# A change to a kernel

A Trainium2 kernel in raw Bass. Each change is traced through the code before it is run; then its result is given, and at the end why.

## The inputs

From the reference program:

~~~python
D_MODEL = 1024
BATCH = 1
SEQ = 512
DEPTH = 1
N_ATT_HEADS = 8
HEAD_DIM = 64
ATT_WIDTH = N_ATT_HEADS * HEAD_DIM
Q_BLOCK = 128
CONV_WIDTH = 512
CONV_K = 3
N_GROUPS = 4
EXPERTS_PER_GROUP = 4
N_EXPERTS = N_GROUPS * EXPERTS_PER_GROUP
TOP_K_IN_GROUP = 2
D_EXPERT = 256
PLE_DIM = 256
EPS = 1e-6
NEG_INF = -1e30
PROJ_SIZES = (ATT_WIDTH, ATT_WIDTH, ATT_WIDTH, N_ATT_HEADS,
              CONV_WIDTH, CONV_WIDTH, CONV_WIDTH, D_MODEL, D_MODEL)
PROJ_WIDTH = 3 * ATT_WIDTH + N_ATT_HEADS + 3 * CONV_WIDTH + 2 * D_MODEL
GRID_W = 64
CTX_LEN = 256
RET_HEADS = 8
RET_QK_DIM = 64
RET_V_DIM = 128
RET_QK_WIDTH = RET_HEADS * RET_QK_DIM
RET_V_WIDTH = RET_HEADS * RET_V_DIM
CHUNK = 128
ROPE_BASE = 10000.0
FOURIER_GROUPS = 4
FOURIER_GROUP_DIM = 128
FOURIER_WIDTH = FOURIER_GROUPS * FOURIER_GROUP_DIM
Q_OFF = 0
K_OFF = Q_OFF + RET_QK_WIDTH
V_OFF = K_OFF + RET_QK_WIDTH
G_OFF = V_OFF + RET_V_WIDTH
F_OFF = G_OFF + RET_V_WIDTH
IN_COLS = F_OFF + FOURIER_WIDTH
def setup_inputs(seed=0):
    out = dict(first_inputs(seed))
    for name, value in second_inputs(seed + 1).items():
        if name != "x":
            out[name + "_2"] = value
    return out
def setup_inputs(seed=0):
    import zlib
    import numpy as np
    out = dict(_drawn_inputs(seed))
    spreads = {}
    factors = {'q_norm_g': 4.123,
     'k_norm_g': 5.447,
     'b_rg': 6.3,
     'b_re': 7.76,
     'ple_norm_g': 6.836,
     'b_mod_2': 6.312,
     'norm1_w_2': 6.115,
     'b_branch_gate_2': 39.984,
     'norm2_w_2': 4.328,
     'conv_b_2': 8.0}
    for name, (base, spread) in spreads.items():
        noise = np.random.default_rng([zlib.crc32(name.encode()), seed]).standard_normal(out[name].shape)
        drawn = base * np.exp(spread * noise) if base else spread * noise
        out[name] = __import__('jax').numpy.asarray(drawn.astype(out[name].dtype))
    for name, factor in factors.items():
        out[name] = (out[name] * factor).astype(out[name].dtype)
    return out
~~~

## The kernel

This version passes the check below. Parts that the changes do not touch are left out, as marked.

~~~python
from contextlib import ExitStack
import numpy as np
import concourse.bass as bass
from concourse import mybir
F32 = mybir.dt.float32
F32R = mybir.dt.float32r
I32 = mybir.dt.int32
ALU = mybir.AluOpType
ACT = mybir.ActivationFunctionType
AX = mybir.AxisListType
P = 128
T = 512
D = 1024
KC = D // P
NT = T // P
# ... lines 16 to 24 left out
GROUPS, PER_GROUP = 4, 4
EXPERTS = GROUPS * PER_GROUP
ROUTE = GROUPS + EXPERTS
# ... lines 28 to 53 left out
N_ATT, N_MOE, N_PLE, N_RET, N_FFN, N_OUT = range(6)
# ... lines 55 to 60 left out
TOP = 2
PAIRS = TOP * T
EXTRA = PAIRS // P - 1
SLOTS = EXPERTS + EXTRA
STEPS = SLOTS
UNITS = 3 * STEPS
NOWHERE = 4096
RC_U = 0
RC_PLACE = RC_U + P
RC_TIE = RC_PLACE + P
RC_CODE = RC_TIE + 16
RC_LEVEL = RC_CODE + 2 * TOP * NT
RC_FULL = RC_LEVEL + 3
RC_HOME = RC_FULL + 3
RC_OWN = RC_HOME + EXPERTS
RC_SLOT = RC_OWN + EXPERTS
RC_AWAY = RC_SLOT + SLOTS
RC_UPTO = RC_AWAY + 2 * SLOTS
RC_COLS = RC_UPTO + EXTRA
def shape_constants():
# ... lines 81 to 95 left out
    to = np.concatenate([t[0::2], t[1::2]])
# ... lines 97 to 102 left out
    four, expert = np.arange(4), np.arange(EXPERTS)
# ... lines 104 to 106 left out
    tail = np.concatenate([P * np.arange(1, 4), P * np.arange(1, 4), EXPERTS - 1 - expert, expert, np.arange(SLOTS),
                           np.full(2 * SLOTS, NOWHERE / P), np.arange(EXTRA)])
# ... lines 109 to 122 left out
def build(nc, a, const, out):
    scratch_c = nc.dram_tensor("scratch_c", [HEADS, T], F32, kind="Internal").ap()
    h_rows = nc.dram_tensor("h_rows", [T, D], F32, kind="Internal").ap()
    y_rows = nc.dram_tensor("y_rows", [PAIRS, D], F32, kind="Internal").ap()
    scratch_x = nc.dram_tensor("scratch_x", [P, KC * T], F32, kind="Internal").ap()
    root = ExitStack()
    with root:
        def buffers(stack):
            def sb(name, shape, dt=F32):
                return stack.enter_context(nc.sbuf_tensor(name, shape, dt))
            return sb
        def semaphores(*names):
            return {n: root.enter_context(nc.semaphore(n)) for n in names}
        sb = buffers(root)
# ... lines 137 to 139 left out
        with ExitStack() as s:
            sb = buffers(s)
            w_hi_more = [sb(f"w_hi_more{j}", [P, 16, P], F32R) for j in range(2)]
            w_lo_more = [sb(f"w_lo_more{j}", [P, 16, P], F32R) for j in range(2)]
        sb = buffers(root)
# ... lines 145 to 160 left out
        with ExitStack() as s:
            sb = buffers(s)
# ... lines 163 to 166 left out
        with ExitStack() as s:
            fd = buffers(s)("fd", [P, 4, NT, 2 * P])
        x = buffers(root)("x", [P, KC, T])
        first = ExitStack()
        sb = buffers(first)
        d_hi = sb("d_hi", [P, KC, T], F32R)
        d_lo = sb("d_lo", [P, KC, T], F32R)
        with ExitStack() as s:
            sb = buffers(s)
# ... lines 176 to 179 left out
        with ExitStack() as gates:
            ga = buffers(gates)("ga", [P, KC, T])
            with ExitStack() as s:
                sb = buffers(s)
# ... lines 184 to 191 left out
                with ExitStack() as r:
                    c_row = buffers(r)("c_row", [HEADS, T])
# ... lines 194 to 204 left out
            with ExitStack() as s:
                sb = buffers(s)
# ... lines 207 to 209 left out
        first.close()
        moe = ExitStack()
        sb = buffers(moe)
        s_hi, s_lo = [sb("s_hi0", [P, KC, P], F32R)], [sb("s_lo0", [P, KC, P], F32R)]
        with ExitStack() as s:
            raw_first = buffers(s)("raw_first", [P, 16, P])
        s_hi.append(sb("s_hi1", [P, KC, P], F32R))
        s_lo.append(sb("s_lo1", [P, KC, P], F32R))
# ... lines 218 to 224 stand in the diff
        p_in = sb("p_in", [P, NT, PLE])
        p_hi = sb("p_hi", [P, 2, T], F32R)
        p_lo = sb("p_lo", [P, 2, T], F32R)
        last_pick = p_lo[:, 0, :]
        table = sb("table", [P, 8], I32)
        at_row = sb("at_row", [P, 2, SLOTS], I32)
        last_row = sb("last_row", [P, 1])
        comb_s = sb("comb_s", [P, SLOTS])
        pl = sb("pl", [P, KC, T])
        with ExitStack() as s:
            sb = buffers(s)
# ... lines 236 to 240 left out
        with ExitStack() as s:
            sb = buffers(s)
            y_sb = sb("y_sb", [P, D])
            act_u = sb("act_u", [P, 2, 2 * P])
            hid = sb("hid", [P, 2, 2 * P])
            g_hi = sb("g_hi", [P, 2, 2, P], F32R)
            g_lo = sb("g_lo", [P, 2, 2, P], F32R)
        sb = buffers(moe)
        h_tok = sb("h_tok", [P, NT, D])
        with ExitStack() as s:
            h32 = buffers(s)("h32", [P, KC, T])
        with ExitStack() as s:
            y_back = buffers(s)("y_back", [P, TOP, NT, D])
        raw_more = [sb(f"raw_more{j}", [P, 16, P]) for j in range(2)]
        hg = [sb(f"hg{j}", [P, D]) for j in range(2)]
        wr_raw = sb("wr_raw", [P, KC, ROUTE])
        rc = sb("rc", [P, RC_COLS])
        b_route = sb("b_route", [P, ROUTE])
        rt = sb("rt", [P, NT, ROUTE])
        versus = sb("versus", [P, NT * 5, 4, 4])
        beaten = sb("beaten", [P, NT, ROUTE])
        g_mask = sb("g_mask", [P, NT, GROUPS])
        g_exp = sb("g_exp", [P, NT, GROUPS])
        chosen = sb("chosen", [P, NT, EXPERTS])
        choice = sb("choice", [P, TOP, NT, EXPERTS])
        picked = sb("picked", [P, TOP, NT, EXPERTS])
        value = sb("value", [P, TOP, NT])
        home = sb("home", [P, TOP, NT])
        place = sb("place", [P, TOP, NT])
        slot_of = sb("slot_of", [P, TOP, NT])
        comb = sb("comb", [P, TOP, NT])
# ... lines 272 to 274 left out
        over = sb("over", [P, EXPERTS, 3])
        extra = sb("extra", [P, 1 + EXPERTS])
        ahead = sb("ahead", [P, EXPERTS])
        beyond = sb("beyond", [P, EXPERTS])
        past = sb("past", [P, TOP * NT, 3])
        tiles = sb("tiles", [P, TOP * NT])
        in_slot = sb("in_slot", [P, TOP * NT, SLOTS])
        coded = sb("coded", [P, TOP * NT, 2, SLOTS])
        passed = sb("passed", [P, EXTRA, EXPERTS - 1])
# ... lines 284 to 286 left out
        with ExitStack() as s:
            sb = buffers(s)
            hc_hi = sb("hc_hi", [P, KC, CTX], F32R)
            hc_lo = sb("hc_lo", [P, KC, CTX], F32R)
        gf = buffers(second)("gf", [P, KC, T])
        f_t = gf[:, 4:8, :]
        with ExitStack() as s:
            yr_lo = buffers(s)("yr_lo", [P, KC, T], F32R)
        yr = buffers(second)("yr", [P, KC, T])
        gr = buffers(second)("gr", [P, KC, T])
        with ExitStack() as s:
            sb = buffers(s)
# ... lines 299 to 316 left out
            step = sb("step", [P, 2, 4])
        with ExitStack() as s:
            with ExitStack() as r:
                yr_hi = buffers(r)("yr_hi", [P, KC, T], F32R)
            sb = buffers(s)
# ... lines 322 to 328 left out
        with ExitStack() as s:
            sb = buffers(s)
# ... lines 331 to 333 left out
        psum = root.enter_context(nc.psum_tensor("psum", [P, 8, T], F32))
        G = semaphores(
# ... lines 336 to 342 left out
            "pre_ready", "h_hi_ready", "h_lo_ready",
# ... lines 344 to 373 left out
        def product(pe, to, j, tile, hi, lo, k, last, n=T):
# ... lines 375 to 378 left out
        def half_slot(pe, j, half, tile_of, bank, chunks=KC, between=None):
# ... lines 380 to 399 left out
        def add_square(dve, r, c, norms=None):
# ... lines 401 to 405 left out
            else:
                dve.wait_ge(G["ss_added"], 8 * (r - 1) + c)
                dve.tensor_tensor(ss[:, :], ss[:, :], sq[:, c % 2, :], ALU.add).then_inc(G["ss_added"], 1)
# ... lines 409 to 422 left out
        def norm_hi(act, n, shift=None, between=None):
            for c in range(KC):
# ... lines 425 to 429 left out
                ins.then_inc(G["h_hi_ready"], 1)
# ... lines 431 to 437 left out
        def norm_lo(dve, n, c, shift=None):
            dve.wait_ge(G["h_hi_ready"], 8 * n + c + 1)
# ... lines 440 to 442 left out
            else:
                ins = dve.scalar_tensor_tensor(out=h_lo[:, c, :], in0=pre[:, c % 2, :], scalar=shift(c),
                                               in1=hi, op0=ALU.add, op1=ALU.subtract)
# ... lines 446 to 520 left out
        def start_vector(dve):
            dve.memset(eps[:, :], EPS).then_inc(H["t_y"], 1)
            dve.memset(u_zero, 0.0).then_inc(M["m_y_lo"], 1)
            dve.memset(ones[:, :], 1.0).then_inc(W["wm_free"], 2)
            dve.memset(silu_c[:, 0:4, :], 0.0).then_inc(W["wm_mod"], 1)
            dve.memset(silu_c[:, 4:8, :], 0.0).then_inc(W["wm_silu"], 1)
# ... lines 527 to 571 left out
        def forget_scalar(act):
# ... lines 573 to 582 left out
            act.wait_ge(W["wm_mod"], 1)
            act.wait_ge(W["wm_silu"], 1)
            act.wait_ge(S["v_copied"], 1)
            for v in range(2):
                act.activation(silu_c[:, :, v:v + 1], vec[:, V_C + 8 * v:V_C + 8 * v + 8]
                               .rearrange("p (k o) -> p k o", o=1), ACT.Silu).then_inc(W["wm_silu"], 1)
        def forget_vector(dve):
# ... lines 590 to 596 left out
            dve.tensor_tensor_scan(c_row[:, :], f_one, f_z, 0.0, ALU.mult, ALU.add).then_inc(FG["c_row"], 1)
# ... lines 598 to 607 left out
        W = semaphores("wm_silu", "wm_in0", "wm_in1", "wm_free", "wm_mod")
        def mod_load(sp, m, k):
            sp.wait_ge(W["wm_free"], 8 * m + k - 7)
            sp.dma_start(wm_raw[:, k % 2, :], a["w_mod_2"][k * P:(k + 1) * P, bass.ds(4 * T * m - 4 * T, 4 * T)])\
              .then_inc(W[f"wm_in{k % 2}"], 16)
        def mod_product(pe, m, k):
            if k == 0:
                pe.wait_ge(W["wm_silu"], 3)
                pe.wait_ge(W["wm_mod"], 3 * m - 2)
            pe.wait_ge(W[f"wm_in{k % 2}"], 64 * m + 16 * (k // 2) - 48)
# ... lines 618 to 620 left out
            done.then_inc(W["wm_free"], 1)
        def mod_copy(act, m):
            act.wait_ge(W["wm_free"], 8 * m + 2)
            act.wait_ge(M["m_qk"], 2 * m + 1)
            act.activation(mod_row[:, :], psum[:, MODS, :], ACT.Copy).then_inc(W["wm_mod"], 1)
        def mod_turn(pe, m):
            pe.wait_ge(W["wm_mod"], 3 * m - 1)
            for b in range(4):
                done = pe.transpose(psum[:, MODS, b * P:(b + 1) * P], mod_row[:, b * P:(b + 1) * P], ident)
            done.then_inc(W["wm_mod"], 1)
        def mod_bias(dve, m):
            dve.wait_ge(W["wm_mod"], 3 * m)
            block = psum[:, MODS, :].rearrange("p (b i w) -> p i b w", b=4, i=4)
            for v in range(2):
                done = dve.tensor_tensor(mod[:, bass.ds(16 * m - 16, 16), v].rearrange("p (i b) -> p i b", b=4),
                                         block[:, :, :, v],
                                         vec[:, bass.ds(V_BMOD + 16 * m - 16, 16)].rearrange("p (i b) -> p i b", b=4),
                                         ALU.add)
            done.then_inc(W["wm_mod"], 1)
# ... lines 640 to 695 left out
        def turn_y(pe, m, u):
            pe.wait_ge(M["m_y_tok"], 4 * m + u + 1)
            pe.wait_ge(M["m_y_lo"], 4 * m + u + 1)
            if isinstance(m, int):
                pe.wait_ge(W["wm_mod"], 10)
# ... lines 701 to 875 left out
        def mix_vector(dve):
            forget_vector(dve)
            def soften(m, u):
# ... lines 879 to 883 left out
                dve.scalar_tensor_tensor(out=prob[:, :, 0:n], in0=psum[:, S0:S0 + 2, 0:n], scalar=HEAD_DIM ** -0.5,
                                         in1=bias_qk[:, :, 0:n], op0=ALU.mult, op1=ALU.add).then_inc(M["m_logits"], 1)
# ... lines 886 to 927 left out
            def pair(m, rest, take_y):
# ... lines 929 to 950 left out
                for i in (1, 2):
                    dve.wait_ge(M["m_conv"], 3 * m + i)
                    dve.scalar_tensor_tensor(out=pre[:, 1, :], in0=u_pad[:, i:i + T], scalar=taps(m, i),
                                             in1=pre[:, 1, :], op0=ALU.mult, op1=ALU.add).then_inc(M["m_conv"], 1)
# ... lines 955 to 1000 left out
            def step(m, later):
                g = G_MERGE + 2 * m
                if not later:
                    rest[0]()
                pe.wait_ge(G["lo_ready"], g + 1)
                if later:
                    pe.wait_ge(MG["g_gb"], 2 * m)
                else:
                    pe.wait_ge(M["m_ga"], 8)
                for half in range(2):
                    half_slot(pe, j, half, of_pairs, half)
                    if not later:
                        rest[1 + half]()
                if later:
                    pe.wait_ge(MG["g_sum"], 2 * m)
                else:
                    rest[3]()
                    pe.wait_ge(M["m_y_lo"], 17)
                    pe.wait_ge(M["m_yc_lo"], 4)
                pe.wait_ge(G["lo_ready"], g + 2)
                for half in range(2):
                    for part in range(2):
                        for k in range(4):
                            t, c = of_pairs(half, 4 * part + k), 4 * part + k
                            to = psum[:, 4 + 2 * part + half, :]
                            pe.matmul(to, w_hi[1 - j][:, t, :], d_hi[:, c, :], start=(k == 0), stop=False)
                            pe.matmul(to, w_hi[1 - j][:, t, :], d_lo[:, c, :], start=False, stop=False)
                            done = pe.matmul(to, w_lo[1 - j][:, t, :], d_hi[:, c, :], start=False, stop=(k == 3))
                    done.then_inc(G["chunk_done"], 1)
# ... lines 1030 to 1034 left out
            def step(m, later):
                g = G_MERGE + 2 * m
                if not later:
                    rest[0]()
                split_hi(act, g + 1, 1 - j)
                for i in range(2):
                    if not later:
                        rest[1 + i]()
                    act.wait_ge(G["chunk_done"], 2 * g + i + 1)
                    if later:
                        act.wait_ge(MG["g_lo"], 2 * m + i - 1)
                    act.activation(gb[:, i, :], psum[:, i, :], ACT.Sigmoid).then_inc(MG["g_gb"], 1)
                if not later:
                    rest[3]()
                split_hi(act, g + 2, j)
                for i in range(2):
                    act.wait_ge(MG["g_sum"], 2 * m + i + 1)
                    act.activation(m_hi[:, bass.ds(2 * m + i, 1), :], gb[:, i:i + 1, :], ACT.Copy)\
                       .then_inc(MG["g_hi"], 1)
# ... lines 1054 to 1056 left out
        def merge_vector(dve, rest):
            j = G_MERGE % 2
            def step(m, later):
                g = G_MERGE + 2 * m
                if not later:
                    rest[0]()
                split_lo(dve, g + 1, 1 - j)
                if not later:
                    for left in rest[1:]:
                        left()
                split_lo(dve, g + 2, j)
                for i in range(2):
                    dve.wait_ge(G["chunk_done"], 2 * g + i + 3)
                    dve.wait_ge(MG["g_gb"], 2 * m + i + 1)
                    dve.tensor_tensor(gb[:, i, :], gb[:, i, :], psum[:, 6 + i, :], ALU.mult).then_inc(MG["g_terms"], 1)
                    dve.tensor_tensor(sq[:, i:i + 1, :], ga[:, bass.ds(2 * m + i, 1), :], psum[:, 4 + i:5 + i, :],
                                      ALU.mult).then_inc(MG["g_terms"], 1)
                    dve.wait_ge(MG["g_terms"], 4 * m + 2 * i + 2)
                    dve.tensor_tensor(gb[:, i, :], gb[:, i, :], sq[:, i, :], ALU.add).then_inc(MG["g_sum"], 1)
                    dve.wait_ge(MG["g_hi"], 2 * m + i + 1)
                    dve.tensor_tensor(m_lo[:, bass.ds(2 * m + i, 1), :], gb[:, i:i + 1, :],
                                      m_hi[:, bass.ds(2 * m + i, 1), :].bitcast(F32), ALU.subtract)\
                       .then_inc(MG["g_lo"], 1)
# ... lines 1080 to 1107 left out
        def add_vector(dve, g0, j0, r, norms, by=None, tiles=(16,) * 4, between={}):
            for s in range(4):
# ... lines 1110 to 1113 left out
                for i in range(2):
# ... lines 1115 to 1119 left out
                    if by is None:
                        ins = dve.tensor_tensor(x[:, c, :], x[:, c, :], bank, ALU.add)
                    else:
                        ins = dve.scalar_tensor_tensor(out=x[:, c, :], in0=bank, scalar=by(c), in1=x[:, c, :],
                                                       op0=ALU.mult, op1=ALU.add)
# ... lines 1125 to 1162 left out
        def embed_chunk(pe, c):
            if c == 0:
                pe.wait_ge(L["p_split"], 2)
                pe.wait_ge(G["lo_ready"], G_PLE + 1)
            if c == 3:
                pe.wait_ge(G["x_ready"], 8 * R_WO + 8)
            if c >= 5:
                pe.wait_ge(L["p_done"], c - 4)
            for k in range(2):
                done = product(pe, psum[:, EMBED_BANKS[c], :], G_PLE % 2, 8 * k + c, p_hi, p_lo, k, k == 1)
            done.then_inc(G["chunk_done"], 1) if c in (3, 7) else done.then_inc(L["p_bank"], 1)
        def copy_embedded(act, c):
            act.wait_ge(*((G["chunk_done"], 2 * G_PLE + 1 + c // 4) if c in (3, 7) else (L["p_bank"], c + 1 - c // 4)))
            act.activation(pl[:, c, :], psum[:, EMBED_BANKS[c], :], ACT.Copy).then_inc(L["p_done"], 1)
        E = semaphores("e_wr", "e_matched", "e_chain", "e_shift", "e_exp", "e_routed", "e_hot", "e_stored",
                       "e_hg0", "e_hg1", "e_in0", "e_in1", "e_in2", "e_in3", "e_whi", "e_wlo", "e_used",
                       "e_turned", "e_hi", "e_lo", "e_silu", "e_hid", "e_ycopy", "e_ystore")
        CHOSEN, PLACED, COMBINED, WEIGHED, TABLED, LAST_PICKED = 1, 2, 3, 4, 5, 6
        SCORED, RANKED, MATCHED, LISTED, SHARED = 1, 6, KC + 2, KC + 3, KC + 4
# ... lines 1182 to 1188 stand in the diff
                    eng.dma_start(wr_raw[:, :, c0:c0 + n], a[src].rearrange("(k p) n -> p k n", p=P))\
                       .then_inc(E["e_wr"], 16)
            for src, c0, n in (("b_rg", 0, GROUPS), ("b_re", GROUPS, EXPERTS)):
                eng.dma_start(b_route[:, c0:c0 + n], a[src].rearrange("(o n) -> o n", o=1).to_broadcast([P, n]))\
                   .then_inc(E["e_wr"], 16)
            eng.dma_start(rc[:, :], const["route"]).then_inc(E["e_wr"], 16)
        def route_tensor(pe):
            for c in range(3):
                embed_chunk(pe, c)
            norm_mean(pe, N_MOE)
            for c in range(3, 5):
                embed_chunk(pe, c)
            pe.wait_ge(E["e_wr"], 80)
            for c in range(KC):
                pe.wait_ge(G["pre_ready"], 8 * N_MOE + c + 1)
# ... lines 1204 to 1207 left out
            def turn_rows(c):
                if c >= 2:
                    pe.wait_ge(G["h_hi_ready"], 8 * N_MOE + c - 1)
# ... lines 1211 to 1215 left out
            pe.wait_ge(E["e_routed"], CHOSEN)
            pe.matmul(psum[:, ROUTE_BANK, RANK0:RANK0 + NT * EXPERTS], rc[:, RC_U:RC_U + P],
                      chosen[:, :, :].rearrange("p i e -> p (i e)"), start=True, stop=False)
            for i in range(NT):
                for later in range(i + 1, NT + 1):
                    c0 = RANK0 + later * EXPERTS
                    done = pe.matmul(psum[:, ROUTE_BANK, c0:c0 + EXPERTS], ones[:, :], chosen[:, i, :], start=False,
                                     stop=(i == NT - 1))
# ... lines 1224 to 1240 stand in the diff
                act.wait_ge(E["e_matched"], SCORED + c + 1 + c // 4)
                act.activation(h_tok[:, :, c * P:(c + 1) * P],
                               psum[:, 2 + c % 2, :].rearrange("p (i n) -> p i n", n=P), ACT.Copy)\
                   .then_inc(G["h_hi_ready"], 1)
            for c in range(5):
                copy_embedded(act, c)
            unit_hi(act, 0)
            for c in range(4):
                copy_rows(c)
            for n, shifted in enumerate((g_exp[:, :, :], gap[:, :])):
                act.wait_ge(E["e_shift"], n + 1)
# ... lines 1252 to 1259 stand in the diff
                dve.scalar_tensor_tensor(out=h32[:, c, :], in0=x[:, c, :], scalar=vec[:, V_FFN_G + c:V_FFN_G + c + 1],
                                         in1=rstd[:, :], op0=ALU.mult, op1=ALU.mult).then_inc(G["pre_ready"], 1)
            unit_lo(dve, 0)
            n = [0]
            def step(ins):
                n[0] += 1
                ins.then_inc(E["e_chain"], 1)
                dve.wait_ge(E["e_chain"], n[0])
# ... lines 1268 to 1271 left out
            def const_row(col, w):
                return rc[:, col:col + w]
# ... lines 1274 to 1279 left out
            step(dve.tensor_tensor(rt[:, :, :], psum[:, ROUTE_BANK, 0:P].rearrange("p (i n) -> p i n", n=32)[:, :, 0:ROUTE],
                                   rows(b_route[:, :], NT), ALU.add))
# ... lines 1282 to 1285 left out
            step(dve.tensor_tensor(flat_versus, flat_versus, rows(const_row(RC_TIE, 16), NT * 5), ALU.is_gt))
            step(dve.tensor_reduce(beaten[:, :, :].rearrange("p i (s e) -> p (i s) e", e=4), versus[:, :, :, :], AX.X, ALU.add))
# ... lines 1288 to 1292 left out
            dve.scalar_tensor_tensor(out=four(chosen[:, :, :]), in0=in_group, scalar=float(TOP), in1=by_group, op0=ALU.is_lt,
                                     op1=ALU.mult).then_inc(E["e_routed"], 1)
            for j in range(TOP):
                step(dve.scalar_tensor_tensor(out=four(choice[:, j, :, :]), in0=in_group, scalar=float(j), in1=by_group,
                                              op0=ALU.is_equal, op1=ALU.mult))
            step(dve.tensor_reduce(g_top[:, :], rt[:, :, 0:GROUPS], AX.X, ALU.max))
            dve.tensor_tensor(g_exp[:, :, :], rt[:, :, 0:GROUPS], wide(g_top[:, :], GROUPS), ALU.subtract)\
               .then_inc(E["e_shift"], 1)
            for j in range(TOP):
                step(dve.tensor_tensor(picked[:, j, :, :], choice[:, j, :, :], rt[:, :, GROUPS:ROUTE], ALU.mult))
            step(dve.tensor_reduce(value[:, :, :], picked[:, :, :, :], AX.X, ALU.add))
            dve.tensor_tensor(gap[:, :], value[:, 1, :], value[:, 0, :], ALU.subtract).then_inc(E["e_shift"], 1)
            for j in range(TOP):
                step(dve.tensor_tensor(picked[:, j, :, :], choice[:, j, :, :], rows(const_row(RC_OWN, EXPERTS), NT), ALU.mult))
            step(dve.tensor_reduce(home[:, :, :], picked[:, :, :, :], AX.X, ALU.add))
            step(dve.memset(extra[:, 0:1], 0.0))
# ... lines 1309 to 1314 stand in the diff
            step(dve.tensor_tensor(beyond[:, :], ahead[:, :], const_row(RC_HOME, EXPERTS), ALU.add))
            step(dve.tensor_tensor(flat_choice(picked), flat_choice(choice), flat_rank
                                   .rearrange("p (o n) -> p o n", o=1).to_broadcast([P, TOP, NT * EXPERTS]), ALU.mult))
            step(dve.tensor_reduce(place[:, :, :], picked[:, :, :, :], AX.X, ALU.add))
            by_pair = lambda v: v[:, :, :].rearrange("p j i -> p (j i)")
            step(dve.tensor_tensor(past[:, :, :], wide(by_pair(place), 3), rows(const_row(RC_FULL, 3), TOP * NT), ALU.is_ge))
            step(dve.tensor_reduce(tiles[:, :], past[:, :, :], AX.X, ALU.add))
            step(dve.scalar_tensor_tensor(out=by_pair(place), in0=tiles[:, :], scalar=-float(P), in1=by_pair(place), op0=ALU.mult,
                                          op1=ALU.add))
            step(dve.tensor_tensor(by_expert(picked), by_expert(choice), rows(beyond[:, :], TOP * NT), ALU.mult))
            step(dve.tensor_reduce(slot_of[:, :, :], picked[:, :, :, :], AX.X, ALU.add))
            step(dve.scalar_tensor_tensor(out=by_pair(slot_of), in0=tiles[:, :], scalar=1.0, in1=by_pair(slot_of), op0=ALU.is_ge,
                                          op1=ALU.mult))
            step(dve.tensor_tensor(by_pair(home), by_pair(home), tiles[:, :], ALU.add))
            step(dve.tensor_tensor(slot_of[:, :, :], slot_of[:, :, :], home[:, :, :], ALU.add))
            slots = slot_of[:, :, :].rearrange("p j i -> p (j i)")
            step(dve.tensor_tensor(in_slot[:, :, :], wide(slots, SLOTS), rows(const_row(RC_SLOT, SLOTS), TOP * NT), ALU.is_equal))
            codes = rc[:, RC_CODE:RC_LEVEL].rearrange("p (n v o) -> p n v o", v=2, o=1).to_broadcast([P, TOP * NT, 2, SLOTS])
            dve.tensor_tensor(coded[:, :, :, :], in_slot[:, :, :].rearrange("p n (o s) -> p n o s", o=1)
                              .to_broadcast([P, TOP * NT, 2, SLOTS]), codes, ALU.mult).then_inc(E["e_hot"], 1)
            places = place[:, :, :].rearrange("p j i -> p (j i)")
            for m in range(TOP * NT):
                dve.tensor_scalar(hot[:, m, :], const_row(RC_PLACE, P), places[:, m:m + 1], None, ALU.is_equal)\
                   .then_inc(E["e_hot"], 1)
            dve.wait_ge(E["e_matched"], LISTED)
            listed = psum[:, ROUTE_BANK, LIST0:LIST0 + 2 * SLOTS]
            dve.tensor_copy(at_row[:, :, :], listed.rearrange("p (v s) -> p v s", v=2)).then_inc(E["e_routed"], 1)
            step(dve.tensor_copy(last_row[:, :], listed[:, SLOTS - 1:SLOTS]))
            dve.wait_ge(E["e_exp"], 2)
            step(dve.tensor_reduce(g_sum[:, :], g_exp[:, :, :], AX.X, ALU.add))
            step(dve.scalar_tensor_tensor(out=g_sum[:, :], in0=gap[:, :], scalar=1.0, in1=g_sum[:, :], op0=ALU.add, op1=ALU.mult))
            step(dve.reciprocal(comb[:, 0, :], g_sum[:, :]))
            step(dve.tensor_tensor(comb[:, 1, :], comb[:, 0, :], gap[:, :], ALU.mult))
            dve.tensor_tensor(in_slot[:, :, :], in_slot[:, :, :], wide(comb[:, :, :].rearrange("p j i -> p (j i)"), SLOTS),
                              ALU.mult).then_inc(E["e_routed"], 1)
            step(dve.tensor_tensor(passed[:, :, :], rows(ahead[:, 1:EXPERTS], EXTRA),
                                   wide(const_row(RC_UPTO, EXTRA), EXPERTS - 1), ALU.is_le))
            assert n[0] == ROUTE_STEPS, n
        def route_late(dve):
            dve.wait_ge(E["e_matched"], SHARED)
            dve.tensor_copy(comb_s[:, :], psum[:, ROUTE_BANK, COMB0:COMB0 + SLOTS])\
               .then_inc(E["e_routed"], 1)
            dve.tensor_reduce(table_f[:, :], passed[:, :, :], AX.X, ALU.add).then_inc(G["h_lo_ready"], 8)
            dve.wait_ge(G["h_lo_ready"], 8 * N_MOE + 8)
# ... lines 1359 to 1369 left out
        def tokens_of(s):
            b = HT_BANK if s else HID_BANK
# ... lines 1372 to 1374 left out
        def moe_sync(sp):
# ... lines 1376 to 1378 left out
            expert = list(range(EXPERTS)) + [None] * EXTRA
            def load(u, pieces):
# ... lines 1381 to 1383 left out
                elif u % 2:
                    sp.wait_ge(G["lo_ready"], G_PLE + u // 2)
                elif u == 2:
# ... lines 1387 to 1389 left out
            def load_in(n, part):
                if n == EXPERTS and part == 0:
                    sp.wait_ge(E["e_routed"], TABLED)
                if expert[n] is None:
                    expert[n] = sp.value_load(table[0:1, n - EXPERTS:n - EXPERTS + 1], min_val=0, max_val=EXPERTS - 1)
# ... lines 1395 to 1401 left out
            def store_tokens():
                to = h_rows.rearrange("(i p) d -> p i d", p=P)
                for half in range(2):
                    sp.wait_ge(G["h_hi_ready"], 8 * N_MOE + 4 * half + 4)
                    sp.dma_start(to[:, :, half * T:(half + 1) * T], h_tok[:, :, half * T:(half + 1) * T])\
# ... lines 1407 to 1415 left out
                    sp.wait_ge(E["e_matched"], SHARED)
                    sp.dma_start(tokens[:, :], const["tokens"]).then_inc(E["e_wr"], 16)
                if n == 8:
                    sp.wait_ge(E["e_routed"], LAST_PICKED)
                    sp.dma_start(ctx_in[:, :, :], a["ctx_2"].rearrange("(i p) n -> p i n", p=P)).then_inc(L["ctx_in"], 16)
            load_down(STEPS - 1)
        def moe_gpsimd(pool):
            pool.wait_ge(G["chunk_done"], 2 * (G_WO + 3) + 2)
# ... lines 1424 to 1430 stand in the diff
                                        bounds_check=T - 1, oob_is_err=False).then_inc(E[f"e_hg{s % 2}"], 16)
            def store_y(s):
                pool.indirect_dma_start(y_rows, bass.IndirectOffsetOnAxis(ap=at_row[:, 1, s:s + 1], axis=0),
                                        y_sb[:, :], None, bounds_check=PAIRS - 1, oob_is_err=False)\
                    .then_inc(E["e_ystore"], 16)
# ... lines 1436 to 1448 stand in the diff
                    store_y(n - 1)
            pool.wait_ge(E["e_ystore"], 16 * SLOTS)
            wait_unit_lo(pool, UNITS - 1)
            pool.wait_ge(E["e_turned"], tokens_turned(SLOTS - 1))
            from_rows = y_rows.rearrange("(j i p) d -> p j i d", j=TOP, p=P)
            for half in range(2):
                for j in range(TOP):
                    pool.dma_start(y_back[:, j, :, half * T:(half + 1) * T], from_rows[:, j, :, half * T:(half + 1) * T])\
                        .then_inc(E[f"e_hg{half}"], 16)
        def hidden_turned(n):
            return 2 * n + 3 - n // (SLOTS - 1)
        def tokens_turned(s):
            return 2 * s if s else 1
        def unit_hi(act, u):
            if u >= UNITS:
                return
            b = u % 4
            act.wait_ge(E[f"e_in{b}"], 32 * (u // 4) + 32)
            if u >= 4:
                act.wait_ge(E["e_used"], u - 3)
            elif u % 2:
                act.wait_ge(G["chunk_done"], 2 * (G_WO + 3 + u // 2) + 2)
            act.activation(u_hi[b][:, :, :], raw_of(u)[:, :, :], ACT.Copy).then_inc(E["e_whi"], 1)
        def unit_lo(eng, u):
            if u >= UNITS:
                return
            b = u % 4
            eng.wait_ge(E["e_whi"], u + 1)
            eng.tensor_tensor(u_lo[b][:, :, :], raw_of(u)[:, :, :], u_hi[b][:, :, :].bitcast(F32), ALU.subtract)\
               .then_inc(E["e_wlo"], 1)
        def pick_bank(c):
# ... lines 1480 to 1495 stand in the diff
            def share():
                pe.wait_ge(E["e_routed"], COMBINED)
                for n in range(TOP * NT):
                    done = pe.matmul(psum[:, ROUTE_BANK, COMB0:COMB0 + SLOTS], hot[:, n, :], in_slot[:, n, :],
                                     start=(n == 0), stop=(n == TOP * NT - 1))
                done.then_inc(E["e_matched"], 1)
            def gate_up(n, part):
                u = unit_in(n, part)
# ... lines 1504 to 1519 left out
            def turn_hidden(n):
# ... lines 1521 to 1524 left out
                for j in range(2):
                    done = pe.transpose(psum[:, HID_BANK + n % 2, j * P:(j + 1) * P], of_j[:, j, :], ident)
                done.then_inc(E["e_turned"], 1)
            def down(n):
# ... lines 1529 to 1532 left out
                else:
                    pe.wait_ge(L["p_done"], 7)
                pe.wait_ge(E["e_lo"], hidden_turned(n))
                wait_unit_lo(pe, u)
                for j in range(2):
                    t_hi, t_lo = g_hi[:, n % 2, j, :], g_lo[:, n % 2, j, :]
                    for half in range(2):
                        to, c0 = psum[:, Y_BANK + half, :], j * D + half * T
                        pe.matmul(to, t_hi, flat(u_hi[b])[:, c0:c0 + T], start=(j == 0), stop=False)
# ... lines 1542 to 1548 stand in the diff
                if n:
                    turn_hidden(n - 1)
                if n + 1 < SLOTS:
                    turn_tokens(n + 1)
                gate_up(n, 1)
                if n:
                    down(n - 1)
            turn_hidden(STEPS - 1)
            down(STEPS - 1)
            pe.wait_ge(E["e_lo"], LAST)
            pe.wait_ge(E["e_routed"], LAST_PICKED)
            y_hi, y_lo = (flat(v[(SLOTS - 2) % 2]) for v in (s_hi, s_lo))
            for c in range(KC):
                if c >= 6:
                    pe.wait_ge(E["e_chain"], ROUTE_STEPS + c - 5)
                pe.matmul(psum[:, pick_bank(c), :], y_hi[:, c * P:(c + 1) * P], last_pick, start=True, stop=False)
                pe.matmul(psum[:, pick_bank(c), :], y_lo[:, c * P:(c + 1) * P], last_pick, start=False, stop=True)\
                  .then_inc(E["e_turned"], 1)
            for c in range(KC):
                if c % 4 == 0:
                    pe.wait_ge(E["e_chain"], ROUTE_STEPS + KC + c // 4 + 1)
# ... lines 1570 to 1573 left out
                done.then_inc(L["turned"], 1)
        def moe_scalar(act):
            def tokens_hi(s):
                if s == 1:
                    wait_unit_lo(act, 0)
                act.wait_ge(E["e_turned"], tokens_turned(s))
                act.activation(s_hi[s % 2][:, :, :], tokens_of(s), ACT.Copy).then_inc(E["e_hi"], 1)
            def copy_y(n):
                act.wait_ge(E["e_used"], unit_down(n) + 1)
# ... lines 1583 to 1593 stand in the diff
                if n >= 2:
                    act.wait_ge(E["e_hid"], n - 1)
                act.activation(act_u[:, n % 2, :], psum[:, n % 2, 0:2 * P], ACT.Silu).then_inc(E["e_silu"], 1)
                unit_hi(act, 3 * n + 4)
                if n:
                    copy_y(n - 1)
                unit_hi(act, 3 * n + 5)
                act.wait_ge(E["e_turned"], hidden_turned(n))
                if n >= 2:
                    act.wait_ge(E["e_used"], unit_down(n - 2) + 1)
                act.activation(g_hi[:, n % 2, :, :], psum[:, HID_BANK + n % 2, 0:2 * P].rearrange("p (j t) -> p j t", j=2),
                               ACT.Copy).then_inc(E["e_hi"], 1)
                if n + 2 < SLOTS:
                    tokens_hi(n + 2)
                unit_hi(act, 3 * n + 6)
            act.wait_ge(E["e_used"], UNITS)
            act.activation(flat(s_hi[(SLOTS - 2) % 2]).rearrange("p (b t) -> p b t", b=2), psum[:, Y_BANK:Y_BANK + 2, :],
                           ACT.Copy).then_inc(E["e_hi"], 1)
            split_hi(act, G_PG, G_PG % 2)
            for c in range(KC):
                square(act, R_MOE, c)
        def moe_vector(dve):
# ... lines 1616 to 1624 stand in the diff
            for n in range(STEPS):
                dve.wait_ge(E["e_silu"], n + 1)
                if n >= 2:
                    dve.wait_ge(E["e_turned"], hidden_turned(n - 2))
                dve.scalar_tensor_tensor(out=hid[:, n % 2, :], in0=psum[:, n % 2, 2 * P:4 * P], scalar=comb_s[:, n:n + 1],
                                         in1=act_u[:, n % 2, :], op0=ALU.mult, op1=ALU.mult).then_inc(E["e_hid"], 1)
                unit_lo(dve, 3 * n + 4)
                unit_lo(dve, 3 * n + 5)
                dve.wait_ge(E["e_hi"], hidden_turned(n))
                dve.tensor_tensor(g_lo[:, n % 2, :, :], psum[:, HID_BANK + n % 2, 0:2 * P].rearrange("p (j t) -> p j t", j=2),
                                  g_hi[:, n % 2, :, :].bitcast(F32), ALU.subtract).then_inc(E["e_lo"], 1)
                if n + 2 < SLOTS:
                    tokens_lo(n + 2)
                if n == 6:
                    dve.wait_ge(E["e_wr"], 96)
                    dve.tensor_scalar(last_pick, tokens[:, :], last_row[:, 0:1], None, ALU.is_equal).then_inc(E["e_routed"], 1)
                unit_lo(dve, 3 * n + 6)
            dve.wait_ge(E["e_hi"], LAST)
            mine = (SLOTS - 2) % 2
            dve.tensor_tensor(flat(s_lo[mine]).rearrange("p (b t) -> p b t", b=2), psum[:, Y_BANK:Y_BANK + 2, :],
                              flat(s_hi[mine]).rearrange("p (b t) -> p b t", b=2).bitcast(F32), ALU.subtract).then_inc(E["e_lo"], 1)
            for c in range(KC):
                dve.wait_ge(E["e_turned"], LAST + c)
                dve.tensor_tensor(x[:, c, :], x[:, c, :], psum[:, pick_bank(c), :], ALU.add).then_inc(E["e_chain"], 1)
            split_lo(dve, G_PG, G_PG % 2)
            for half in range(2):
                cols = slice(half * T, (half + 1) * T)
                dve.wait_ge(E[f"e_hg{half}"], 16 * ((SLOTS + 1 - half) // 2 + TOP))
                dve.tensor_tensor(y_back[:, 0, :, cols], y_back[:, 0, :, cols], y_back[:, 1, :, cols], ALU.add)\
                   .then_inc(E["e_chain"], 1)
            dve.wait_ge(E["e_chain"], ROUTE_STEPS + KC)
            for c in range(KC):
                dve.wait_ge(L["turned"], c + 2)
                dve.tensor_tensor(x[:, c, :], x[:, c, :], psum[:, c % 4, :], ALU.add).then_inc(G["x_ready"], 1)
                if c:
                    add_square(dve, R_MOE, c - 1, N_MOE + 1)
            add_square(dve, R_MOE, KC - 1, N_MOE + 1)
        def ple_sync(sp):
            for s in range(4):
# ... lines 1664 to 1727 left out
        def ple_vector(dve):
            norm_dve(dve, N_PLE, lambda c: vec[:, V_PLE_G + c:V_PLE_G + c + 1])
            dve.wait_ge(W["wm_mod"], 10)
            for n, (v, scale, col) in enumerate(((0, 8, V_N1), (1, 8, V_N1), (0, 32, V_N2))):
                dve.scalar_tensor_tensor(out=gain[:, n, :], in0=mod[:, scale:scale + 8, v], scalar=1.0,
                                         in1=vec[:, col:col + 8], op0=ALU.add, op1=ALU.mult).then_inc(L["gains"], 1)
            for s in range(4):
# ... lines 1735 to 1738 left out
                for i in range(2):
# ... lines 1740 to 1746 left out
                    dve.tensor_tensor(x[:, c, :], x[:, c, :], sig[:, i, :], ALU.add).then_inc(G["x_ready"], 1)
# ... lines 1748 to 1759 left out
        def context_vector(dve):
# ... lines 1761 to 1767 left out
            for c in range(KC):
# ... lines 1769 to 1771 left out
                dve.scalar_tensor_tensor(out=hc_lo[:, c, :], in0=ctx_pre[:, c % 2, :], scalar=mod[:, c, 1:2],
                                         in1=hc_hi[:, c, :].bitcast(F32), op0=ALU.add, op1=ALU.subtract)\
# ... lines 1774 to 2031 left out
        def ret_states(dve, m):
# ... lines 2033 to 2035 left out
            for n in range(NT):
                for d in range(2):
# ... lines 2038 to 2040 left out
                    else:
                        dve.wait_ge(H["t_state"], 8 * m + 2 * n + d - 1)
                        ins = dve.scalar_tensor_tensor(out=state[:, d, n, :], in0=state[:, d, n - 1, :],
                                                       scalar=step[:, d, bass.ds(m, 1)], in1=block, op0=ALU.mult,
                                                       op1=ALU.add)
                    ins.then_inc(H["t_state"], 1)
        def ret_center(dve, m, h):
            dve.wait_ge(H["t_mean"], 2 * m + h + 1)
            dve.wait_ge(H["t_y"], 2 * m + h + 1)
            dve.scalar_tensor_tensor(out=cen[:, :], in0=psum[:, X0, :], scalar=-1.0 / RET_V, in1=o_buf[:, :],
                                     op0=ALU.mult, op1=ALU.add).then_inc(H["t_cen"], 1)
# ... lines 2052 to 2061 left out
        def ret_vector(dve):
# ... lines 2063 to 2069 left out
            def rotate(m, i):
# ... lines 2071 to 2077 left out
                dve.tensor_tensor(out[:, 0:T], out[:, 0:T], tmp, ALU.add).then_inc(H["t_qk"], 1)
# ... lines 2079 to 2109 left out
        def ret_gpsimd(pool):
# ... lines 2111 to 2116 left out
            pool.tensor_tensor(near[:, :, :], near[:, :, :], near_b[:, :, :], ALU.add).then_inc(H["t_tab"], 1)
# ... lines 2118 to 2139 left out
        def four_tensor(pe):
# ... lines 2141 to 2165 left out
            for t in range(12):
# ... lines 2167 to 2177 left out
                elif t < 6:
# ... lines 2179 to 2238 left out
        def four_vector(dve):
# ... lines 2240 to 2275 left out
            for c in range(KC):
# ... lines 2277 to 2286 left out
                dve.tensor_tensor(pre[:, c % 2, :], pre[:, c % 2, :], gr[:, c, :], ALU.add).then_inc(Z["z_sum"], 1)
# ... lines 2288 to 2351 left out
        def ffn_vector(dve):
            norm_dve(dve, N_FFN, lambda c: gain[:, 2, c:c + 1], lambda c: mod[:, 24 + c, 0:1])
            def body(q, n):
                g, r, j0 = G_FFN + 12 * q, R_FFN + q, G_FFN % 2
                for s in range(n):
                    at = 8 * q + s
                    split_lo(dve, g + s + 1, (j0 + s + 1) % 2, 16 if s + 1 < n else 2 * n)
                    for half in range(2):
# ... lines 2360 to 2362 left out
                        dve.scalar_tensor_tensor(out=buf[:, 1:T], in0=bank[:, 0:T - 1],
                                                 scalar=vec[:, bass.ds(V_CONV2 + col, 1)], in1=buf[:, 1:T],
                                                 op0=ALU.mult, op1=ALU.add).then_inc(V["v_conv"], 1)
                        dve.wait_ge(V["v_conv"], 4 * at + 2 * half + 1)
                        dve.scalar_tensor_tensor(out=buf[:, 0:T - 1], in0=bank[:, 1:T],
                                                 scalar=vec[:, bass.ds(V_CONV2 + 4 * FC + col, 1)],
                                                 in1=buf[:, 0:T - 1], op0=ALU.mult, op1=ALU.add)\
# ... lines 2370 to 2470 left out
~~~

## The check

Each version is built for the chip and then run in the instruction-level simulator with its race detector on. The run must end, and the outputs must be finite and agree with the reference within bounds. A version can fail by a data race, a semaphore race, a deadlock, NaN or inf, wrong values, a read of memory that it has not written, or a refusal by the build. The simulator fills memory that was never written with NaN and refuses most reads of bytes that still belong to an earlier tile.

## Change 1, to the kernel above

~~~diff
--- before.py
+++ after.py
@@ -218,7 +218,10 @@
         with ExitStack() as s:
             ctx_in = buffers(s)("ctx_in", [P, 2, D])
         with ExitStack() as s:
-            hot = buffers(s)("hot", [P, TOP * NT, P])
+            sb = buffers(s)
+            hot = sb("hot", [P, TOP * NT, P])
+            own = sb("own", [P, NT, P])
+            own_key = sb("own_key", [P, NT])
         with ExitStack() as s:
             tokens = buffers(s)("tokens", [P, T])
         sb = buffers(moe)
@@ -1182,7 +1185,7 @@
         ROUTE_BANK, HT_BANK, Y_BANK, HID_BANK = 7, 6, 4, 2
         RANK0, LIST0, COMB0 = 2 * P, 3 * P, 3 * P + 2 * SLOTS
         LAST = 2 * SLOTS + 1
-        ROUTE_STEPS = 36
+        ROUTE_STEPS = 37
         def route_load(eng):
             for src, c0, n in (("w_rg", 0, GROUPS), ("w_re", GROUPS, EXPERTS)):
                 with nc.allow_non_contiguous_dma(reason="a few columns of weights"):
@@ -1224,17 +1227,30 @@
             done.then_inc(E["e_matched"], 1)
             for c in range(4, KC):
                 turn_rows(c)
-            for c in range(5, 7):
-                embed_chunk(pe, c)
+            of_tok = h_tok[:, :, :].rearrange("p i (f k) -> p i k f", k=KC)
+            def pick_first(k):
+                for i in range(NT):
+                    done = pe.matmul(psum[:, HID_BANK + k // 4, (k % 4) * P:(k % 4 + 1) * P], of_tok[:, i, k, :],
+                                     own[:, i, :], start=(i == 0), stop=(i == NT - 1))
+                if k == KC - 1:
+                    done.then_inc(E["e_turned"], 1)
+            pe.wait_ge(G["h_hi_ready"], 8 * N_MOE + 8)
+            pe.wait_ge(E["e_hot"], NT)
+            for k in range(4):
+                pick_first(k)
+            embed_chunk(pe, 5)
             listed = psum[:, ROUTE_BANK, LIST0:LIST0 + 2 * SLOTS]
-            pe.wait_ge(E["e_hot"], 1)
+            pe.wait_ge(E["e_hot"], NT + 1)
             pe.matmul(listed, ones[:, :], rc[:, RC_AWAY:RC_AWAY + 2 * SLOTS], start=True, stop=False)
             for n in range(TOP * NT):
-                pe.wait_ge(E["e_hot"], n + 2)
+                pe.wait_ge(E["e_hot"], NT + n + 2)
                 done = pe.matmul(listed, hot[:, n, :], coded[:, n, :, :].rearrange("p v s -> p (v s)"), start=False,
                                  stop=(n == TOP * NT - 1))
             done.then_inc(E["e_matched"], 1)
-            embed_chunk(pe, 7)
+            for k in range(4, KC):
+                pick_first(k)
+            for c in range(6, KC):
+                embed_chunk(pe, c)
         def route_scalar(act):
             norm_rstd(act, N_MOE)
             def copy_rows(c):
@@ -1252,8 +1268,7 @@
                 act.activation(shifted, shifted, ACT.Exp).then_inc(E["e_exp"], 1)
             for c in range(4, KC):
                 copy_rows(c)
-            for c in range(5, KC):
-                copy_embedded(act, c)
+            copy_embedded(act, 5)
         def route_vector(dve):
             dve.wait_ge(G["rstd_ready"], 2 * N_MOE + 2)
             for c in range(KC):
@@ -1309,6 +1324,12 @@
             dve.wait_ge(E["e_matched"], RANKED)
             flat_rank = psum[:, ROUTE_BANK, RANK0:RANK0 + NT * EXPERTS]
             total = psum[:, ROUTE_BANK, RANK0 + NT * EXPERTS:RANK0 + (NT + 1) * EXPERTS]
+            step(dve.scalar_tensor_tensor(out=own_key[:, :], in0=chosen[:, :, 0], scalar=float(PAIRS),
+                                          in1=flat_rank.rearrange("p (i e) -> p i e", e=EXPERTS)[:, :, 0],
+                                          op0=ALU.mult, op1=ALU.add))
+            for i in range(NT):
+                dve.tensor_scalar(own[:, i, :], const_row(RC_PLACE, P), float(PAIRS), own_key[:, i:i + 1], ALU.add,
+                                  ALU.is_equal).then_inc(E["e_hot"], 1)
             step(dve.tensor_tensor(over[:, :, :], wide(total, 3), rows(const_row(RC_LEVEL, 3), EXPERTS), ALU.is_gt))
             step(dve.tensor_reduce(extra[:, 1:], over[:, :, :], AX.X, ALU.add))
             step(dve.tensor_tensor_scan(ahead[:, :], ones[:, 0:EXPERTS], extra[:, 0:EXPERTS], 0.0, ALU.mult, ALU.add))
@@ -1424,7 +1445,7 @@
             for j in range(2):
                 pool.memset(hg[j][:, :], 0.0).then_inc(W["wm_silu"], 1)
             def gather(s):
-                if s >= 2:
+                if s >= 3:
                     pool.wait_ge(E["e_turned"], tokens_turned(s - 2))
                 pool.indirect_dma_start(hg[s % 2][:, :], None, h_rows,
                                         bass.IndirectOffsetOnAxis(ap=at_row[:, 0, s:s + 1], axis=0),
@@ -1436,13 +1457,13 @@
             pool.wait_ge(E["e_stored"], 32)
             pool.wait_ge(E["e_routed"], PLACED)
             pool.wait_ge(W["wm_silu"], 5)
-            for s in range(2):
+            for s in (1, 2):
                 gather(s)
             pool.memset(y_sb[:, :], 0.0).then_inc(W["wm_silu"], 1)
             pool.wait_ge(W["wm_silu"], 6)
             store_y(SLOTS - 1)
             for n in range(STEPS):
-                if n + 2 < SLOTS:
+                if 0 < n < SLOTS - 2:
                     gather(n + 2)
                 if n:
                     pool.wait_ge(E["e_ycopy"], n)
@@ -1480,16 +1501,14 @@
             return (6, 7, 0, 1, 2, 3, 6, 7)[c]
         def moe_tensor(pe):
             def turn_tokens(s):
-                pe.wait_ge(E[f"e_hg{s % 2}"], 16 * (s // 2) + 16)
+                pe.wait_ge(E[f"e_hg{s % 2}"], 16 * ((s + 1) // 2))
                 if s >= 2:
                     pe.wait_ge(E["e_lo"], tokens_turned(s - 1))
-                elif s == 1:
+                else:
                     pe.wait_ge(L["p_done"], 8)
                     pe.wait_ge(E["e_routed"], WEIGHED)
-                else:
-                    pe.wait_ge(G["h_hi_ready"], 8 * N_MOE + 8)
                 of_k = hg[s % 2][:, :].rearrange("p (f k) -> p k f", k=KC)
-                b = HT_BANK if s else HID_BANK
+                b = HT_BANK
                 for k in range(KC):
                     done = pe.transpose(psum[:, b + k // 4, (k % 4) * P:(k % 4 + 1) * P], of_k[:, k, :], ident)
                 done.then_inc(E["e_turned"], 1)
@@ -1542,7 +1561,6 @@
                         pe.matmul(to, t_hi, flat(u_lo[b])[:, c0:c0 + T], start=False, stop=False)
                         done = pe.matmul(to, t_lo, flat(u_hi[b])[:, c0:c0 + T], start=False, stop=(j == 1))
                 done.then_inc(E["e_used"], 1)
-            turn_tokens(0)
             share()
             for n in range(STEPS):
                 gate_up(n, 0)
@@ -1583,11 +1601,13 @@
                 act.wait_ge(E["e_ystore"], 16 * n + 16)
                 act.activation(y_sb[:, :].rearrange("p (b t) -> p b t", b=2), psum[:, Y_BANK:Y_BANK + 2, :], ACT.Copy)\
                    .then_inc(E["e_ycopy"], 1)
+            unit_hi(act, 1)
             tokens_hi(0)
-            unit_hi(act, 1)
+            for c in range(6, KC):
+                copy_embedded(act, c)
             unit_hi(act, 2)
+            unit_hi(act, 3)
             tokens_hi(1)
-            unit_hi(act, 3)
             act.wait_ge(E["e_stored"], 32)
             for n in range(STEPS):
                 act.wait_ge(E["e_used"], unit_in(n, 1) + 1)
@@ -1616,9 +1636,9 @@
             def tokens_lo(s):
                 dve.wait_ge(E["e_hi"], tokens_turned(s))
                 dve.tensor_tensor(s_lo[s % 2][:, :, :], tokens_of(s), s_hi[s % 2][:, :, :].bitcast(F32), ALU.subtract).then_inc(E["e_lo"], 1)
+            unit_lo(dve, 1)
             tokens_lo(0)
             route_late(dve)
-            unit_lo(dve, 1)
             unit_lo(dve, 2)
             tokens_lo(1)
             unit_lo(dve, 3)
~~~

### Trace

1. The diff hunk by hunk.
- Buffers: `own` [P, 4, 128] and `own_key` [P, 4] join `hot` on its temporary stack.
- `ROUTE_STEPS` goes 36 to 37.
- `route_tensor`: `pick_first(k)` writes banks 2 and 3 from `h_tok` and `own`, and increments `e_turned`. `e_hot` thresholds move by NT. Embed chunks 6 and 7 move later.
- `route_scalar`: of chunks 5 to 7, only chunk 5 is still copied there.
- `route_vector`: adds one `step` for `own_key` and four `own` writes on `e_hot`.
- `moe_gpsimd`: gathers start at s = 1, 2; the wait applies from s = 3; the loop gathers for `0 < n < SLOTS - 2`.
- `turn_tokens`: new `e_hg` threshold, with `p_done` 8 for s = 1; `turn_tokens(0)` is gone.
- `moe_scalar`, `moe_vector`: unit 1 goes ahead of token tile 0; chunks 6 and 7 are copied after `tokens_hi(0)`; unit 3 on ACT goes ahead of `tokens_hi(1)`.

2. Constants. T = 512, TOP = 2, so PAIRS = 1024, EXTRA = 1024/128 - 1 = 7, SLOTS = 16 + 7 = 23 = STEPS, NT = 4, KC = 8.

3. Does `own` select slot 0's tokens? `own_key = chosen * 1024 + rank` for expert 0, and `own` tests `RC_PLACE + 1024 == own_key`. If `RC_PLACE` holds 0..127 (its values are in left-out lines), a token matches only when it chose expert 0 with rank below 128. That agrees with `place` and `tiles` for slot 0. The integers stay below 2^24, so VectorE's fp32 arithmetic is exact on them. The in1 operand of the `own_key` instruction is its only PSUM tensor, since `chosen` is in SBUF; the pointer scalar in `own` is a [P, 1] SBUF column. Both forms are legal.

4. Is `pick_first` laid out as the old transpose was? `of_tok` is "p i (f k) -> p i k f", and the gathered tile used "p (f k) -> p k f". Contracting over tokens gives feature by slot position in banks 2 and 3, the same place `tokens_of(0)` reads with `HID_BANK`. Each 128-column group opens with start and finishes before the next opens. A later start clears written-bits in the bank but not data, as the Trainium skill's PSUM page says, so completed groups survive.

5. Are banks 2 and 3 free and `h_tok` complete? `pe.wait_ge(G["h_hi_ready"], 8 * N_MOE + 8)` follows all eight ACT row copies, which both fill `h_tok` and drain those banks. Copies 4 to 7 sit behind `e_shift` 1 and 2. VectorE issues both before waiting for RANKED, and RANKED is signalled before rows 4 to 7 are turned. No cycle here.

6. `e_hot` counts: four `own` writes give 4, `coded` gives 5, and the `hot` writes give 6 to 13. PE waits 4, then 5, then NT + n + 2 = 6 .. 13. These agree. `ROUTE_STEPS` 37 matches the one added `step`.

7. Which bytes does `own` take? `hot` is 8*128*4 = 4096 bytes on a stack that closes, and `p_in` (4*256*4 = 4096, taking PLE as 256) is then allocated from the same start. `own` therefore covers offsets 4096..6143, which is `p_hi[:, 0, :]`, and `own_key` takes the first 16 bytes of `p_hi[:, 1, :]`. Is `p_hi` dead by then? `embed_chunk(pe, 5)` and chunks 6 and 7 still call `product(..., p_hi, p_lo, k, ...)`.

8. Ordering of that overlap: chunks 0 to 4 precede the RANKED increment on PE, and VectorE writes `own` after waiting for RANKED. PE then waits `e_hot` at NT before chunk 5. The accesses are ordered, so no race shows there. Chunks 5 to 7 simply multiply a 0/1 mask in place of half of the split embedding. Under stack allocation `pl` is wrong in those chunks. This is a value fault that does not stop execution.

9. Gathers by hand. Before the loop: s = 1 on `e_hg1`, s = 2 on `e_hg0`. Loop: n = 1 gives s = 3, n = 2 gives s = 4, n = 20 gives s = 22; n = 0, 21 and 22 give none. Even slots are 2, 4, .., 22, which is 11 gathers; odd slots are 1, 3, .., 21, also 11.

10. The tensor waits follow: `16 * ((s + 1) // 2)` is 16 for s = 1 and s = 2, 32 for s = 3 and s = 4, and 176 for s = 21 and s = 22. These match. Reuse of `hg1` at s = 3 waits `tokens_turned(1)` = 2; `hg0` at s = 4 waits 4. `pick_first` supplies the first `e_turned`, so those numbers hold.

11. Who else waits on `e_hg0`? In `moe_vector`, unchanged: `dve.wait_ge(E[f"e_hg{half}"], 16 * ((SLOTS + 1 - half) // 2 + TOP))`. For half 0: (24 // 2 + 2) * 16 = 224. For half 1: (23 // 2 + 2) * 16 = 208. The `y_back` loads in `moe_gpsimd` add TOP = 2 increments of 16 per half.

12. Supply on `e_hg0`: before the change 12 gathers + 2 loads = 14, or 224, meeting the wait exactly. After it, 11 + 2 = 13, or 208. The wait for 224 lacks 16. Supply on `e_hg1` is still 208, so half 1 is met. The `hg` memsets signal `wm_silu`, not `e_hg`, so they add nothing.

13. What stands behind that wait? VectorE stops at half 0 before its `e_chain` increments. PE's last loop waits `ROUTE_STEPS + KC + c // 4 + 1` on `e_chain`, so PE stops as well, and `x_ready` never advances. Pool has no further printed gather. Some lines are left out, but the old total balanced exactly on the printed increments.

14. Remaining places: chunks 6 and 7 are now copied after `tokens_hi(0)`. `turn_tokens(1)` waits `p_done` 8 and the first `down` waits `p_done` 7. `EMBED_BANKS` and the waits in `gate_up` are in left-out lines, so whether `gate_up(0, 0)` can meet those banks is not settled. `unit_hi(3)` comes after the chunk copies, and ACT and VectorE keep the same unit order 1, 2, 3, so `e_whi` and `e_wlo` counts hold.

15. Weighing. The overwritten `p_hi` is met first in time but is ordered and finite, so it would surface only in a comparison of outputs, unless the simulator objects to bytes owned by another tensor. The missing slot 0 gather leaves `e_hg0` at 208 against 224 on every schedule, and the run cannot end. The forecast is a hang at VectorE's `y_back` wait for half 0.

Verdict before the run: it deadlocks (chance of passing: 2 in 100).

### Result

The version read memory that it had not written, or went out of bounds.

~~~text
RuntimeError: Attempt to read data for sbuf tensor p_hi (id: 76) accessed memory that's potentially conflicting with
  - own (line 132, 
~~~

## Trying a fix

Steps 7 and 8 found it: `p_hi` in the message (cut after "line 132,") is read by `embed_chunk(pe, 5)` after `own` took its bytes. `own` needs idle bytes, those of `s_hi0`. Also mended: step 12's `e_hg0` total, and `y_sb`'s memset over `h_tok` before `pick_first` ends.

~~~diff
--- before.py
+++ after.py
@@ -210,4 +210,8 @@
         first.close()
         moe = ExitStack()
+        with ExitStack() as s:
+            sb = buffers(s)
+            own = sb("own", [P, NT, P])
+            own_key = sb("own_key", [P, NT])
         sb = buffers(moe)
         s_hi, s_lo = [sb("s_hi0", [P, KC, P], F32R)], [sb("s_lo0", [P, KC, P], F32R)]
@@ -219,8 +223,5 @@
             ctx_in = buffers(s)("ctx_in", [P, 2, D])
         with ExitStack() as s:
-            sb = buffers(s)
-            hot = sb("hot", [P, TOP * NT, P])
-            own = sb("own", [P, NT, P])
-            own_key = sb("own_key", [P, NT])
+            hot = buffers(s)("hot", [P, TOP * NT, P])
         with ExitStack() as s:
             tokens = buffers(s)("tokens", [P, T])
@@ -1460,4 +1461,5 @@
             for s in (1, 2):
                 gather(s)
+            pool.wait_ge(E["e_turned"], 1)
             pool.memset(y_sb[:, :], 0.0).then_inc(W["wm_silu"], 1)
             pool.wait_ge(W["wm_silu"], 6)
@@ -1670,5 +1672,5 @@
             for half in range(2):
                 cols = slice(half * T, (half + 1) * T)
-                dve.wait_ge(E[f"e_hg{half}"], 16 * ((SLOTS + 1 - half) // 2 + TOP))
+                dve.wait_ge(E[f"e_hg{half}"], 16 * (SLOTS // 2 + TOP))
                 dve.tensor_tensor(y_back[:, 0, :, cols], y_back[:, 0, :, cols], y_back[:, 1, :, cols], ALU.add)\
                    .then_inc(E["e_chain"], 1)
~~~

The 2,064 bytes now fit inside the 4,096 of `s_hi0`, which `tokens_hi(0)` writes only after `e_turned` 1, so `p_hi` survives and no space is added. Both `e_hg` waits become 208, equal to 11 gathers and two loads. Pool's new wait depends on nothing Pool issues later. The main risk is in left-out lines: what `gate_up(0, 0)` waits for before it takes bank 0, and any late reader of the old bytes. Chance of passing: 77 in 100.

The patched version passed the check.

The run bears out that with `own` and `own_key` moved the refusal is gone and the outputs agree; the patched version was not run on a chip. The patch cures the fault and keeps the whole change. The `e_hg` total and Pool's wait before the `y_sb` memset were not run alone, so neither is proven by itself. That memset, and the `store_y(SLOTS - 1)` behind it, now come after `pick_first`. No further place shows in the printed lines; the waits in `gate_up` and `EMBED_BANKS` are left out, so for those only the passing run speaks.

## Why change 1 failed

The rule comes from the check's statement: most reads of bytes that still belong to another tensor are refused, however well the accesses are ordered.

A chip would be harmed by the code's own order: chunks 5 to 7 would multiply mask values (not run).

In the kernel before the change `hot` did not reach `p_hi`, because it ends exactly where `p_in` ends.

The trace in hindsight. Steps 7 and 8 found the overlap with correct arithmetic. Step 8 went wrong in closing it: "This is a value fault that does not stop execution." Step 15 repeated this with "unless the simulator objects to bytes owned by another tensor", leaving as a doubt what the check states outright: the simulator "refuses most reads of bytes that still belong to an earlier tile". The order in step 8 is that case, and it is met on every schedule before the MoE loop begins. Ordering excludes a race, not this refusal.

Step 8's "half" holds for `p_hi` alone, not for `p_lo`, and even there it is slightly short: `own_key` spoils four columns of `p_hi[:, 1, :]` as well, with values that are not a 0/1 mask.

The second fault, steps 9 to 13, recounts correctly, but it lies later and no run reached it. The patched version waits for 208 on both halves.

The trace also passed over the `y_sb` memset. Steps 4 and 5 follow `h_tok` only until it is filled. Pool waits for PLACED, which follows LISTED, and PE runs `pick_first` for k = 4 to 7 after LISTED, so nothing printed held the memset behind those reads. No run tested this alone.

To carry over. When a buffer is added to a stack that closes, add up its bytes against the tensors allocated next, and check for any read of those tensors that comes after the new buffer is written and before they are written afresh. In this check most such reads are refused even when every access is ordered. When a change adds a later reader of an old buffer, check also who writes the tensors that share its bytes.
